# A change to a kernel

A Trainium2 kernel in raw Bass. Each change is traced through the code before it is run; then its result is given, and at the end why.

## The inputs

From the reference program:

~~~python
D_MODEL = 1024
BATCH = 1
SEQ = 1024
DEPTH = 1
DEC_BATCH = 8
DEC_SEQ = 8
PAST_LEN = 1024
PAGE_SIZE = 128
N_HEADS = 8
HEAD_DIM = 64
V_DIM = 2 * HEAD_DIM
QK_WIDTH = N_HEADS * 2 * HEAD_DIM
ATTN_WIDTH = N_HEADS * V_DIM
POOL_WINDOWS = (2, 4, 8, 16)
N_POOL_GROUPS = len(POOL_WINDOWS)
POOL_WIDTH = 1024
POOL_GROUP = POOL_WIDTH // N_POOL_GROUPS
POOL_BUF = max(POOL_WINDOWS) - 1
D_FF = 2816
CONV_W = 3
FFN_BUF = CONV_W - 1
Q_BLOCK = 128
EPS = 1e-6
NEG = -1e30
IN_WIDTH = 2 * QK_WIDTH + ATTN_WIDTH + POOL_WIDTH + 2 * D_MODEL
SPLITS = (QK_WIDTH, 2 * QK_WIDTH, 2 * QK_WIDTH + ATTN_WIDTH,
          2 * QK_WIDTH + ATTN_WIDTH + POOL_WIDTH,
          2 * QK_WIDTH + ATTN_WIDTH + POOL_WIDTH + D_MODEL)
kernel_name = "diffattn_pool_gated_hybrid_step"
~~~

The reference program's inputs, by name, type and shape:

~~~text
x_prompt: float32 [1, 1024, 1024]
x_sample: float32 [8, 8, 1024]
cache_k: float32 [1, 80, 128, 8, 128]
cache_v: float32 [1, 80, 128, 8, 128]
state_pool: float32 [1, 8, 15, 1024]
state_ffn_conv: float32 [1, 8, 2, 5632]
page_table: int32 [8, 8]
norm_mix: float32 [1, 1024]
w_in: float32 [1, 1024, 6144]
q_norm: float32 [1, 2, 64]
k_norm: float32 [1, 2, 64]
lambda_q1: float32 [1, 64]
lambda_k1: float32 [1, 64]
lambda_q2: float32 [1, 64]
lambda_k2: float32 [1, 64]
head_norm: float32 [1, 8, 128]
w_pool: float32 [1, 4, 256, 256]
pool_scale: float32 [1, 4, 256]
w_attn_branch: float32 [1, 1024, 1024]
w_pool_branch: float32 [1, 1024, 1024]
w_out: float32 [1, 1024, 1024]
norm_ffn: float32 [1, 1024]
w_up: float32 [1, 1024, 5632]
conv_w: float32 [1, 3, 5632]
conv_b: float32 [1, 5632]
w_down: float32 [1, 2816, 1024]
~~~

## The kernel

This version passes the check below. Parts that the changes do not touch are left out, as marked.

~~~python
from contextlib import ExitStack
import concourse.bass as bass
from concourse import mybir
F32 = mybir.dt.float32
F32R = mybir.dt.float32r
I32 = mybir.dt.int32
ALU = mybir.AluOpType
ACT = mybir.ActivationFunctionType
AX = mybir.AxisListType
P = 128
EPS = 1e-6
NEG = -1e30
# ... lines 13 to 19 left out
):
# ... lines 21 to 23 left out
    NB, NS = x_sample.shape[0], x_sample.shape[1]
    NSAMP = NB * NS
    TOK = SEQ + NSAMP
    QT = SEQ // P
    TT = QT + 1
    NH, VD = cache_k.shape[3], cache_k.shape[4]
    HD = VD // 2
    PAGE = cache_k.shape[2]
    NPG = page_table.shape[1]
    NPHYS = cache_k.shape[1]
    PASTK = NPG * PAGE
# ... lines 35 to 39 left out
    assert (D, SEQ, NH, VD, PAGE, NSAMP, QT) == (NH * VD, QT * P, 8, P, P, 64, 8)
# ... lines 41 to 43 left out
    def rows(t):
        return P if t < QT else NSAMP
# ... lines 46 to 78 left out
    qT_s = const("qT_s", [P, NH, NSAMP])
    kT_s = const("kT_s", [P, NH + 1, NSAMP])
# ... lines 81 to 115 left out
    pgt_at = X_END - fit(NB * NPG)
    assert r.at <= pgt_at
    pgt = at("pgt", [1, NB * NPG], I32, pgt_at)
# ... lines 119 to 124 left out
    with ctx:
        PS = ctx.enter_context(nc.psum_tensor("PS", [P, 8, 512], F32))
# ... lines 127 to 145 left out
        dve_step = sem("dve_step")
# ... lines 147 to 271 left out
        def pe_head(e, h, slot, proj):
            for s in range(TT):
# ... lines 274 to 288 left out
                def matmuls(between):
                    if proj:
                        pe_project(e, h + 1, 1 - slot, s, between)
                    else:
                        pe_chunk(e, s, between)
# ... lines 294 to 336 left out
        def act_evac_qk(e, n, slot, g, use, parts=(0, 1)):
            for part in parts:
                dst, dst_s = ((qT, qT_s), (kT, kT_s))[part]
                e.wait_ge(b7_full, use + part + 1)
                w = 3 * P if g < 2 else 2 * P + NSAMP
# ... lines 342 to 361 left out
        def act_head(e, h, slot, proj, split, stored):
            for s in range(TT):
# ... lines 364 to 372 left out
                def take_matmuls():
                    if proj:
                        act_evac_projection(e, h + 1, 1 - slot, s, stored)
                    else:
                        act_chunk(e, s)
# ... lines 378 to 449 left out
        def dve_sumsq_qk(e, step, n, slot, g):
# ... lines 451 to 453 left out
            e.tensor_reduce(ss[:, 0:12].rearrange("p (t c) -> p t c", t=3),
                            sq[:, :, :].rearrange("p t (c d) -> p t c d", d=HD), AX.X, ALU.add).then_inc(sumsq_qk, 1)
# ... lines 456 to 460 left out
        def dve_max(e, step, h, s):
# ... lines 462 to 464 left out
            step(e.tensor_tensor(diag, diag, causal[:, :].unsqueeze(1).to_broadcast([P, 2, P]), ALU.add))
            step(e.tensor_reduce(row_max[:, s % 2, :], scores_ps[:, :, 0:n], AX.X, ALU.max))
            e.tensor_scalar(negm[:, s % 2, :], row_max[:, s % 2, :], -SCALE, None, ALU.mult).then_inc(negm_ready, 1)
        def dve_probs(e, step, h, s):
# ... lines 469 to 474 left out
            e.scalar_tensor_tensor(out=E[b][:, 0, 0:n], in0=E[b][:, 1, 0:n], scalar=rden[:, b, 1:2],
                                   in1=E[b][:, 0, 0:n], op0=ALU.mult, op1=ALU.add).then_inc(p_ready, 1)
# ... lines 477 to 491 left out
        def dve_phase1(e, step):
            e.memset(sst[:, :, :], 1.0).then_inc(sst_set, 1)
            for slot in range(2):
                step(e.memset(raw[slot][NSAMP:P, QT, :], 0.0))
# ... lines 496 to 509 left out
            e.tensor_reduce(lam_s[:, 0:2], lam_v[:, 0:2, :], AX.X, ALU.add).then_inc(lam_step, 1)
            e.wait_ge(lam_step, 2)
            step(e.tensor_tensor(neglam[:, :], lam_s[:, 3:4], lam_s[:, 2:3], ALU.subtract))
            step(e.tensor_scalar(neglam[:, :], neglam[:, :], -LAMBDA_INIT, None, ALU.add))
# ... lines 514 to 519 left out
            step(e.tensor_scalar(lam_s[:, 0:1], neglam[:, :], -1.0, None, ALU.add))
            step(e.tensor_tensor(coef[:, :], coef[:, :], lam_s[:, 0:1], ALU.mult))
            step(e.tensor_scalar(coef[:, :], coef[:, :], 1.0, None, ALU.add))
# ... lines 523 to 531 left out
        def pool_rstd(e, step, dst, src, width, n):
            step(e.tensor_tensor(dst, src, inv_n[n][:, 0:width], ALU.mult))
            step(e.tensor_tensor(dst, dst, eps_t[0:dst.shape[0], 0:width], ALU.add))
# ... lines 535 to 566 left out
        def pool_constants(e, step):
# ... lines 568 to 577 left out
            for s in (kv_st[0], kv_st[1], o_st, os_st[0], os_st[1], st_st, os_full, os_copied, pt_free,
                      exp_done, pts_copied):
# ... lines 580 to 624 left out
        def sp_store_kv(e, h, slot):
            e.wait_ge(gained_qk, h * 3 + 3)
            for dst_p, dst_s, x in ((k_prompt, k_sample, 1), (v_prompt, v_sample, 2)):
                e.dma_start(dst_p[0, 0][:, bass.ds(h, 1), :].rearrange("(t p) a d -> p t (a d)", p=P),
                            raw[slot][:, 0:QT, x * VD:(x + 1) * VD]).then_inc(kv_st[slot], 16)
                e.dma_start(dst_s[0][:, :, bass.ds(h, 1), :].rearrange("b q a d -> (b q) (a d)"),
                            raw[slot][0:NSAMP, QT, x * VD:(x + 1) * VD]).then_inc(kv_st[slot], 16)
# ... lines 632 to 637 left out
            sp_load_x(e, 0)
            e.dma_start(gain_x[:, :], norm_mix[0:1, :].to_broadcast([P, D])).then_inc(gain_x_ld, 16)
            sp_load_w0(e, 0)
            sp_load_x(e, 1)
            sp_load_w0(e, 1)
            sp_load_w0(e, 2)
            sp_load_x(e, 2)
            for c in range(2):
                e.dma_start(gain_qk[:, c * HD:(c + 1) * HD], q_norm[0, c:c + 1, :].to_broadcast([P, HD])).then_inc(gain_ld, 16)
                e.dma_start(gain_qk[:, VD + c * HD:VD + (c + 1) * HD], k_norm[0, c:c + 1, :].to_broadcast([P, HD])).then_inc(gain_ld, 16)
            e.dma_start(pgt[:, :], page_table.rearrange("b n -> (b n)").rearrange("(a n) -> a n", a=1)
                        ).then_inc(pg_ld, 16)
            for t in range(3, TT):
                sp_load_x(e, t)
            e.wait_ge(w_tail, 3)
            sp_load_w(e, 1)
            e.wait_ge(sumsq_qk, 2)
            for i, v in enumerate((lambda_q1, lambda_q2, lambda_k1, lambda_k2)):
                e.dma_start(sq[:, 0, i * HD:(i + 1) * HD], v[0:1, :].to_broadcast([P, HD])).then_inc(lam_ld, 16)
            with e.Fori(0, NH // 2 - 1) as i:
                for slot in range(2):
                    e.wait_ge(w_tail, (i * 2 + slot) * 3 + 6)
                    sp_load_w(e, i * 2 + slot + 2)
                    sp_store_kv(e, i * 2 + slot, slot)
            fm_load(e, 0, gate_cols(0), lambda: e.wait_ge(w_tail, 3 * NH))
            sp_store_kv(e, NH - 2, 0)
            fm_load(e, 1, gate_cols(1))
            fm_load(e, 2, gate_cols(2))
        HALF_PG = NPG // 2
        STREAM = X0
        RING = STREAM + 5 * fit(KT, P)
        R3 = RING + 2 * fit(TOK)
        R2U = R3 + fit(KT, TOK)
        R2 = R2U + fit(KT, TOK)
        r = Region(RING, R3)
        k_pg = [r(f"k_pg{j}", [P, NH * VD]) for j in range(2)]
        r = Region(R2U, raw_at[1])
        assert R2U >= raw_at[0]
        k_pg += [r(f"k_pg{j}", [P, NH * VD]) for j in range(2, 4)]
        HG = NH // 2
        QG = 6 * NS
        q_blk = [r(f"q_blk{i}", [P, HG * 2 * QG]) for i in range(2)]
        r = Region(raw_at[1], pgt_at)
        v_pg = [r(f"v_pg{j}", [P, NH * VD]) for j in range(5)]
        ktp = [r(f"ktp{i}", [P, HG * PAGE]) for i in range(4)]
        es = [r(f"es{i}", [P, PASTK + PAGE]) for i in range(2)]
        s_new = r("s_new", [P, 2, NSAMP])
        window = r("window", [P, 2 * NSAMP])
        pts = [r(f"pts{i}", [P, NPG if i < 1 else 1, NH * NS]) for i in range(2)]
        v_new = r("v_new", [P, NH * VD])
        os_sb = [r(f"os_sb{i}", [P, 2 * VD]) for i in range(2)]
        pick_r = [r(f"pick_r{i}", [P, NH * NS]) for i in range(2)]
        smax = r("smax", [P, 2, 4])
        snm = r("snm", [P, 2, 1])
        sden = r("sden", [P, 2, 4])
        ga_ring = [r(f"ga_ring{i}", [P, TOK]) for i in range(2)]
        RK, RV = len(k_pg), len(v_pg)
        B_KT, B_S, B_PTS, B_OS = 0, 2, 6, 7
        B_NEW = B_PTS
        pg_ld = sem("pg_ld")
        k_ld = [sem(f"k_ld{j}") for j in range(RK)]
        v_ld = [sem(f"v_ld{j}") for j in range(RV)]
        ga_st = [sem(f"ga_st{i}") for i in range(2)]
        vn_ld = sem("vn_ld")
        qb_ready = sem("qb_ready")
        kt_full = sem("kt_full")
        kt_copied = sem("kt_copied")
        sc_half = sem("sc_half")
        sc_new = sem("sc_new")
        snm_ready = sem("snm_ready")
        es_done = sem("es_done")
        pick_done = sem("pick_done")
        pts_full = sem("pts_full")
        pts_copied = sem("pts_copied")
        v_used = sem("v_used")
        os_full = sem("os_full")
        os_copied = sem("os_copied")
        os_st = [sem(f"os_st{i}") for i in range(2)]
        KT_PER = 2 * NPG
        N_FP = 6
# ... lines 718 to 727 stand in the diff
        def gate_cols(n):
            return w_in_cols(COL_GP + n * P if n < N_FP else COL_GA + (n - N_FP) * P)
        def pe_chunk(e, p, between):
            n, c = divmod(p, NC)
            use = NH * TT + p
            if c == 0:
                e.wait_ge(fw_tail, n + 1)
            e.wait_ge(pj_free, use + 1)
            c0, cw = CHUNKS[c]
            for kt in range(KT):
                if kt in between:
                    between[kt]()
                for w, x, first, last in ((fw_hi, act_hi, True, False), (fw_hi, act_lo, False, False), (fw_lo, act_hi, False, True)):
                    ins = e.matmul(PS[:, PJ + use % 2, 0:cw], w[n % 2][:, kt, :], x[:, kt, c0:c0 + cw],
                                   start=first and kt == 0, stop=last and kt == KT - 1)
            ins.then_inc(pj_full, 1)
        def act_chunk(e, p):
            n, c = divmod(p, NC)
            use = NH * TT + p
            c0, cw = CHUNKS[c]
            if c == 0 and n > N_FP:
                act_spill(e, n - 1)
            if c == 0 and n >= N_FP + 2:
                e.wait_ge(ga_st[(n - N_FP) % 2], 16 * ((n - N_FP) // 2))
            e.wait_ge(pj_full, use + 1)
            dst = sig_p[:, n, c0:c0 + cw] if n < N_FP else ga_ring[(n - N_FP) % 2][:, c0:c0 + cw]
            e.activation(dst, PS[:, PJ + use % 2, 0:cw], ACT.Copy).then_inc(pj_free, 1)
            if c == NC - 1 and n + 2 <= N_U:
                fm_head(e, n + 2, n % 2)
        def act_spill(e, n):
            m = n - N_FP
            e.wait_ge(pj_free, 2 + NH * TT + NC * (n + 1))
            e.dma_start(ga_dram[:, m, :], ga_ring[m % 2][:, :]).then_inc(ga_st[m % 2], 16)
        def pool_chunk(e, p):
            n, c = divmod(p, NC)
            if c == NC - 1 and n + 2 <= N_U:
                fm_tail(e, n + 2, n % 2)
                e.wait_ge(fw_tail, n + 3)
        def sp_chunk(e, p):
            n, c = divmod(p, NC)
            if c == 0 and n >= 1 and n + 2 <= N_U:
                fm_load(e, n + 2, gate_cols(n + 2) if n + 2 < N_U else w_in_cols(COL_U))
        def phase1_over(e):
            e.wait_ge(b7_free, b_use(NH - 1, False, ("o", TT - 1)) + 1)
            e.wait_ge(o_st, NH * 16 + 1)
            for i in range(2):
                e.wait_ge(kv_st[i], NH // 2 * 64 + 1)
        def pe_key_page(e, b, j):
            g = b * NPG + j
            e.wait_ge(k_ld[g % RK], 16 * (g // RK + 1))
            for odd in range(2):
                idx = 2 * j + odd
                e.wait_ge(kt_copied, b * KT_PER + idx - 1 if idx else b * KT_PER)
                for q in range(HG):
                    h = 2 * q + odd
                    ins = e.transpose(PS[:, B_KT + odd, q * PAGE:(q + 1) * PAGE], k_pg[g % RK][:, h * VD:(h + 1) * VD], ident[:, :])
                ins.then_inc(kt_full, 1)
        def queries(b, h):
            return q_blk[b % 2][:, h // 2 * 2 * QG + h % 2 * 4 * NS:][:, 0:4 * NS]
        def pe_page_scores(e, b, j):
            if j == 0:
                e.wait_ge(qb_ready, b + 1)
                e.wait_ge(es_done, b)
            for odd in range(2):
                idx = 2 * j + odd
                e.wait_ge(kt_copied, b * KT_PER + idx + 1)
                for q in range(HG):
                    ins = e.matmul(PS[4 * NS * q:4 * NS * (q + 1), B_S + j // HALF_PG, j % HALF_PG * PAGE:(j % HALF_PG + 1) * PAGE],
                                   queries(b, 2 * q + odd), ktp[idx % 4][:, q * PAGE:(q + 1) * PAGE],
                                   start=odd == 0, stop=odd == 1)
                ins.then_inc(sc_half, 1)
        def pe_new_scores(e, b):
            for odd in range(2):
                for q in range(HG):
                    h = 2 * q + odd
                    ins = e.matmul(PS[4 * NS * q:4 * NS * (q + 1), B_NEW, 0:NSAMP], queries(b, h), kT_s[:, h, :],
                                   start=odd == 0, stop=odd == 1)
# ... lines 805 to 860 stand in the diff
        def act_key_page(e, b, j):
            for odd in range(2):
                idx = 2 * j + odd
                e.wait_ge(kt_full, b * KT_PER + idx + 1)
                if b * KT_PER + idx >= 4:
                    e.wait_ge(sc_half, b * KT_PER + idx - 3)
                e.activation(ktp[idx % 4][:, :], PS[:, B_KT + odd, :], ACT.Copy).then_inc(kt_copied, 1)
        def act_sample_exp(e, b):
            par = b % 2
            e.wait_ge(snm_ready, b + 1)
            e.activation(es[par][:, 0:PASTK], PS[:, B_S:B_S + 2, :].rearrange("p a b -> p (a b)"), ACT.Exp,
                         bias=snm[:, par, :], scale=SCALE, accum_out=sden[:, par, 0:1])
            e.activation(es[par][:, PASTK:PASTK + NSAMP], s_new[:, par, :], ACT.Exp,
                         bias=snm[:, par, :], scale=SCALE, accum_out=sden[:, par, 1:2]).then_inc(es_done, 1)
        def act_take_values(e, b):
            e.wait_ge(os_st[b % 2], b // 2 * (16 * NH) + 1)
            e.wait_ge(os_full, b + 2)
# ... lines 878 to 911 stand in the diff
            step(e.tensor_tensor(smax[:, par, 2:3], smax[:, par, 0:1], smax[:, par, 1:2], ALU.max))
            e.tensor_scalar(snm[:, par, :], smax[:, par, 2:3], -SCALE, None, ALU.mult).then_inc(snm_ready, 1)
            e.wait_ge(es_done, b + 1)
            step(e.tensor_tensor(sden[:, par, 2:3], sden[:, par, 0:1], sden[:, par, 1:2], ALU.add))
            step(e.reciprocal(sden[:, par, 3:4], sden[:, par, 2:3]))
# ... lines 917 to 926 stand in the diff
            step(e.tensor_copy(window[:, NSAMP - NS:NSAMP], new_mask[:, :]))
# ... lines 928 to 938 stand in the diff
                e.wait_ge(sc_half, (b - 1) * KT_PER)
            for c in range(2):
                dst = q_blk[b % 2][:, :].rearrange("p (g r x) -> p g r x", g=HG, r=2)
                src = qT_s[:, :, :].rearrange("p (g r) t -> p g r t", g=HG)
                ins = e.tensor_copy(dst[c * HD:(c + 1) * HD, :, :, c * NS:(c + 1) * NS],
                                    src[c * HD:(c + 1) * HD, :, :, b * NS:(b + 1) * NS])
                if c == 0:
                    step(ins)
            ins.then_inc(qb_ready, 1)
            e.wait_ge(qb_ready, b + 1)
        def pool_phase2(e, step):
            e.wait_ge(b7_free, b_use(NH - 2, True, ("o", TT - 1)) + 1)
            e.wait_ge(kv_st[0], NH // 2 * 64 + 1)
            for par in range(2):
                step(e.memset(q_blk[par][:, :], 0.0))
            e.wait_ge(b7_free, b_use(NH - 1, False, ("k", 2)) + 1)
            for b in range(2):
# ... lines 956 to 967 stand in the diff
                        ).then_inc(sems[g % len(ring)], 16)
        def sp_load_keys(e, g):
            if g >= RK:
                e.wait_ge(kt_full, 2 * (g - RK) + 2)
            sp_load_page(e, g, k_pg, k_ld, cache_k)
        def sp_load_values(e, g):
            if g >= RV:
                e.wait_ge(v_used, g - RV + 1)
            sp_load_page(e, g, v_pg, v_ld, cache_v)
        def sp_load_new_values(e):
            e.dma_start(v_new[0:NSAMP, :], v_sample[0].rearrange("b q h d -> (b q) (h d)")).then_inc(vn_ld, 16)
        def after_first(j):
            return not (isinstance(j, int) and j == 0)
        def sp_phase2(e):
            e.wait_ge(pg_ld, 16)
            e.wait_ge(pj_full, NH * TT)
            for g in range(2):
                sp_load_keys(e, g)
            sp_store_kv(e, NH - 1, 1)
            e.wait_ge(b7_free, b_use(NH - 2, True, ("o", TT - 1)) + 1)
            e.wait_ge(kv_st[0], NH // 2 * 64 + 1)
            for g in range(2, RK):
                sp_load_keys(e, g)
            for p in range(TT):
                sp_chunk(e, p)
            phase1_over(e)
# ... lines 994 to 1012 stand in the diff
        for i in range(2):
            fw_at.append(r.at)
            fw_hi.append(r(f"fw_hi{i}", [P, KT, P], F32R))
            fw_lo.append(r(f"fw_lo{i}", [P, KT, P], F32R))
        dT = at("dT", [P, KT, TOK], F32, R2)
        oT = at("oT", [P, KT, TOK], F32, R2)
        m_hi = at("m_hi", [P, KT, TOK], F32R, R2)
        sa_ring = [at(f"sa_ring{i}", [P, TOK], F32, RING + i * fit(TOK)) for i in range(2)]
        m_lo = at("m_lo", [P, KT, TOK], F32R, R2U)
        sig_p = at("sig_p", [P, KT, TOK], F32, R3)
        UE = BUF + SEQ + NB * (BUF + NS)
        r = Region(R2U, R2)
        u_ext = [r(f"u_ext{i}", [P, UE]) for i in range(2)]
        u_sum = [r(f"u_sum{i}", [P, UE]) for i in range(2)]
        u_col = [r(f"u_col{i}", [P, NSAMP + BUF]) for i in range(2)]
        sp_rows = r("sp_rows", [NB * BUF, D])
        u_rows = r("u_rows", [NSAMP + BUF, D])
        r = Region(R2U, R2)
        gain_rows = r("gain_rows", [2 * KT, P])
        conv_rows = [r(f"conv_rows{i}", [4 * FT, P]) for i in range(2)]
        ffn_rows = r("ffn_rows", [P, 6, P])
        r = Region(RING, R3)
        o_tile = r("o_tile", [P, D])
        o_sq = r("o_sq", [P, D])
        r = Region(late_at, R1)
        conv_c = r("conv_c", [P, 4, 2 * FT])
        ffn_pre = r("ffn_pre", [P, 6, 8, NB * 2])
        st_col = [r(f"st_col{i}", [P, 4, 2 + 2 * NB]) for i in range(2)]
        fw_ld = sem("fw_ld")
        fw_head = sem("fw_head")
        fw_tail = sem("fw_tail")
        fm_full = sem("fm_full")
        fm_free = sem("fm_free")
        prep_ld = sem("prep_ld")
        sp_ld = sem("sp_ld")
        prep_full = sem("prep_full")
        prep_done = sem("prep_done")
        zeros_set = sem("zeros_set")
        pre_full = sem("pre_full")
        pre_copied = sem("pre_copied")
        u_ready = sem("u_ready")
        d_done = sem("d_done")
        ucol_ready = sem("ucol_ready")
        ur_full = sem("ur_full")
        ur_copied = sem("ur_copied")
        ur_st = sem("ur_st")
        gp_done = sem("gp_done")
        d_head = sem("d_head")
        d_tail = sem("d_tail")
        po_head = sem("po_head")
        po_tail = sem("po_tail")
        o_ld = sem("o_ld")
        sumsq_o = sem("sumsq_o")
        rstd_o = sem("rstd_o")
        scaled_o = sem("scaled_o")
        o_tr = sem("o_tr")
        ot_done = sem("ot_done")
        o_head = sem("o_head")
        o_tail = sem("o_tail")
        sa_ld = [sem(f"sa_ld{i}") for i in range(2)]
        sa_done = sem("sa_done")
        m_sum = sem("m_sum")
        m_head = sem("m_head")
        m_tail = sem("m_tail")
        def phase2_over(e):
            e.wait_ge(os_full, NB + 1)
            for i in range(2):
                e.wait_ge(os_st[i], NB // 2 * NH * 16 + 1)
        def fm_done(e, n):
            e.wait_ge(fm_full, n + 3)
        def fm_parts(slot):
            b = 3 * slot
            return ((PS[:, b:b + 2, 0:CW], 0, 2 * CW), (PS[:, b + 2:b + 3, 0:TOK - 2 * CW], 2 * CW, TOK))
        def cols(tile, lo, hi):
            v = tile[:, lo:hi]
            return v.rearrange("p (a b) -> p a b", a=2 if lo == 0 else 1)
        def flat(tile, m):
            return tile[:, bass.ds(m, 1), :].rearrange("p a t -> p (a t)")
        def fm_load(e, n, src, also_wait=None):
            if not (isinstance(n, int) and n == 0):
# ... lines 1093 to 1145 left out
        def pe_phase3(e):
            e.wait_ge(prep_ld, PREP_LOADS * 16)
            e.wait_ge(os_copied, NB + 1)
# ... lines 1149 to 1158 left out
            def u_rows_transpose(m):
# ... lines 1160 to 1162 left out
                e.transpose(PS[0:NSAMP + BUF, 7, 0:P], u_col[m % 2][:, :], ident[:, :]).then_inc(ur_full, 1)
# ... lines 1164 to 1182 left out
            pe_o_transposes(e, 0, NSAMP)
# ... lines 1184 to 1281 left out
        def act_u_rows(e, m):
            e.wait_ge(ur_full, m + 1)
            e.activation(u_rows[:, m * P:(m + 1) * P], PS[0:NSAMP + BUF, 7, 0:P], ACT.Copy).then_inc(ur_copied, 1)
        def dve_pool_tile(e, step, m):
# ... lines 1286 to 1289 left out
            while sh < win:
                dst = u_sum[k % 2]
                a = 2 * sh - 1
                step(e.tensor_tensor(dst[:, a:UE], s[:, a:UE], s[:, a - sh:UE - sh], ALU.add))
# ... lines 1294 to 1305 left out
        def dve_normalize_o(e, step, idx, n_rows=P):
# ... lines 1307 to 1309 left out
            e.tensor_reduce(s, o_sq[0:n_rows, :].rearrange("p (h d) -> p h d", h=NH), AX.X,
                            ALU.add).then_inc(sumsq_o, 1)
# ... lines 1312 to 1320 left out
        def dve_phase3(e, step):
# ... lines 1322 to 1332 left out
            dve_normalize_o(e, step, 0, NSAMP)
# ... lines 1334 to 1345 left out
            dve_take_o(e, 0, NSAMP, SEQ)
# ... lines 1347 to 1364 left out
            def merge(m, slot, between=lambda kt: None):
# ... lines 1366 to 1374 left out
                e.tensor_tensor(sa[:, :], sa[:, :], flat(sig_p, m), ALU.add).then_inc(m_sum, 1)
# ... lines 1376 to 1388 left out
        def pool_phase3(e, step):
# ... lines 1390 to 1395 left out
            for m in range(KT):
# ... lines 1397 to 1402 left out
                e.tensor_copy(u_col[m % 2][:, 0:NSAMP].rearrange("p (b q) -> p b q", b=NB),
                              x[:, BUF + SEQ:UE].rearrange("p (b x) -> p b x", b=NB)[:, :, BUF:BUF + NS]
                              ).then_inc(ucol_ready, 1)
                e.tensor_copy(u_col[m % 2][:, NSAMP:NSAMP + BUF], x[:, SEQ:SEQ + BUF]).then_inc(ucol_ready, 1)
# ... lines 1407 to 1442 left out
        def sp_phase3(e):
            phase2_over(e)
            e.dma_start(sp_rows[:, :], state_pool[0].rearrange("b r n -> (b r) n")).then_inc(sp_ld, 16)
            e.dma_start(o_tile[0:NSAMP, :], o_dram[SEQ:TOK, :]).then_inc(o_ld, 16)
# ... lines 1447 to 1452 left out
            e.dma_start(pool_prompt[0, 0], u_rows[NSAMP:NSAMP + BUF, :]).then_inc(ur_st, 16)
# ... lines 1454 to 1562 left out
        def dve_phase4(e, step):
# ... lines 1564 to 1567 left out
            for t in range(TT):
                e.wait_ge(wo_full, t + 1)
                if t == QT:
                    e.memset(x1[NSAMP:P, t, :], 0.0)
                v = x1[0:rows(t), t, :].rearrange("p (a b) -> p a b", a=2)
                e.tensor_tensor(v, v, PS[0:rows(t), 2 * (t % 2):2 * (t % 2) + 2, :], ALU.add).then_inc(x1_done, 1)
# ... lines 1574 to 1600 left out
        f_hi = [r(f"f_hi{i}", [P, TOK + NSAMP], F32R) for i in range(4)]
# ... lines 1602 to 1638 left out
        def down_tile(u):
            i, half = divmod(u, 2)
# ... lines 1641 to 1693 left out
        def act_phase5(e):
# ... lines 1695 to 1729 left out
            e.activation(y_part[0:NSAMP, :], x1[NSAMP:P, QT, :], ACT.Copy).then_inc(y_upper, 1)
        def dve_conv(e, step, j, par, q):
# ... lines 1732 to 1740 left out
            step(e.tensor_scalar(c, ext[:, 2:FE], tap[2], tap[3], ALU.mult, ALU.add))
            step(e.scalar_tensor_tensor(out=c, in0=ext[:, 1:FE - 1], scalar=tap[1], in1=c, op0=ALU.mult, op1=ALU.add))
            e.scalar_tensor_tensor(out=c, in0=ext[:, 0:FC], scalar=tap[0], in1=c, op0=ALU.mult, op1=ALU.add
                                   ).then_inc(conv_done, 1)
        def dve_product(e, j, par, k):
# ... lines 1746 to 1751 left out
            e.tensor_tensor(f_hi[i][:, TOK:TOK + NSAMP].rearrange("p (b x) -> p b x", b=NB), samples(f_c[1], slice(0, NS)),
                            f_hi[i][:, SEQ:TOK].bitcast(F32).rearrange("p (b x) -> p b x", b=NB),
                            ALU.subtract).then_inc(f_tail, 1)
        def dve_down(e, j):
            for u, (what, t, half) in enumerate(down_uses(j)):
# ... lines 1757 to 1762 left out
                else:
                    v = x1[:, t, half * 512:(half + 1) * 512]
                    ins = e.tensor_tensor(v, v, PS[:, bank, :], ALU.add)
                ins.then_inc(dn_free, 1)
                if u == 5 and isinstance(j, int) and j == UNITS - 1:
                    e.wait_ge(y_upper, 1)
                    e.tensor_tensor(x1[0:NSAMP, QT, :], x1[0:NSAMP, QT, :], y_part[0:NSAMP, :], ALU.add).then_inc(y_added, 1)
# ... lines 1770 to 1857 left out
        def _(e):
            step = Step(e, dve_step)
# ... lines 1860 to 1875 left out
def kernel(**inputs):
# ... lines 1877 to 1891 left out
    for name in _INS:
        a = _np.ascontiguousarray(inputs[name])
        arrays[f"in_{name}_dram"] = a
        args.append(nc.dram_tensor(f"in_{name}_dram", a.shape, _mybir.dt.from_np(a.dtype), kind="ExternalInput").ap())
    for i, s in enumerate(outs):
        args.append(nc.dram_tensor(f"out_{i}_dram", s, _mybir.dt.float32, kind="ExternalOutput").ap())
# ... lines 1898 to 1900 left out
~~~

## The check

Each version is built for the chip and then run in the instruction-level simulator with its race detector on. The run must end, and the outputs must be finite and agree with the reference within bounds. A version can fail by a data race, a semaphore race, a deadlock, NaN or inf, wrong values, a read of memory that it has not written, or a refusal by the build. The simulator fills memory that was never written with NaN and refuses most reads of bytes that still belong to an earlier tile. The race detector takes semaphore waits and drains, with what follows from them, as order. Queue order serves between TensorE's matmuls and transposes, except in the row-tile case below; on another engine it does not order a compute instruction's write after an earlier compute instruction's read, whatever the distance. It also counts as data races, when nothing orders them, two engines on one PSUM bank and 32-partition quadrant, reads included; two matmuls from different row tiles of one tiling mode into one bank and quadrant; and two Pool instructions in which different Q7 cores both read or both write the same 16 partitions, the cores being counted from each operand's start partition. A wait on an engine's compute instruction covers its earlier compute instructions. Most reads of SBUF or PSUM bytes last written under another tensor's name are refused, padding included.

## Change 1, to the kernel above

~~~diff
--- before.py
+++ after.py
@@ -718,10 +718,9 @@
         N_FILL = N_FP + KT
         N_U, N_GP, N_PL, N_PB, N_AB, N_UP = N_FILL, N_FILL + KT, 3 * KT, 4 * KT, 5 * KT, 6 * KT
         NC = len(CHUNKS)
-        places = [(0, j) for j in (0, 2, 4, 6)]
-        for b in range(1, NB):
-            places += [(b, 1), (b, 3), (b, 5), (b, "v")]
-        places.append((NB, "v"))
+        V_LAG = 11
+        STEPS = NB * NPG + V_LAG
+        places = [1, 3, 5] + [b * NPG + j for b in range(1, NB) for j in (0, 2, 4, 6)] + [NB * NPG, NB * NPG + 2]
         CHUNK_AT = {place: TT + i for i, place in enumerate(places)}
         assert TT + len(places) == NC * N_FILL
         ga_dram = nc.dram_tensor("ga_scratch", [P, KT, TOK], F32, kind="Internal").ap()
@@ -805,56 +804,55 @@
             ins.then_inc(sc_new, 1)
         def pe_probs(e, b):
             e.wait_ge(pick_done, b + 1)
+            for j in range(NPG):
+                ins = e.matmul(PS[:, B_PTS, j * NH * NS:(j + 1) * NH * NS], es[b % 2][:, j * PAGE:(j + 1) * PAGE],
+                               pick_r[b % 2][:, :], start=True, stop=True)
+            ins.then_inc(pts_full, 1)
             e.wait_ge(os_copied, b + 1)
             if b == 0:
                 e.wait_ge(b7_free, b_use(NH - 1, False, ("o", TT - 1)) + 1)
             e.matmul(PS[:, B_OS, 2 * VD:2 * VD + NH * NS], es[b % 2][:, PASTK:PASTK + PAGE], pick_r[b % 2][:, :],
-                     start=True, stop=True)
-            for j in range(NPG):
-                ins = e.matmul(PS[:, B_PTS, j * NH * NS:(j + 1) * NH * NS], es[b % 2][:, j * PAGE:(j + 1) * PAGE],
-                               pick_r[b % 2][:, :], start=True, stop=True)
-            ins.then_inc(pts_full, 1)
-        def pe_values_of(e, b, pages):
-            for j in pages:
-                if j == 0:
-                    e.wait_ge(pts_copied, 2 * b + 3)
-                g = b * NPG + j
-                if j < NPG:
-                    e.wait_ge(v_ld[g % RV], 16 * (g // RV + 1))
-                else:
-                    e.wait_ge(vn_ld, 16)
-                v = v_pg[g % RV] if j < NPG else v_new
-                p = pts[0][:, j, :] if j < NPG else pts[1][:, 0, :]
-                for q in range(HG):
-                    ins = e.matmul(PS[4 * NS * q:4 * NS * q + 2 * NS, B_OS, 0:2 * VD],
-                                   p[:, 2 * NS * q:2 * NS * (q + 1)],
-                                   v[:, 2 * VD * q:2 * VD * (q + 1)], start=j == 0, stop=j == NPG)
-                if j < NPG:
-                    ins.then_inc(v_used, 1)
-                else:
-                    ins.then_inc(os_full, 1)
+                     start=True, stop=True).then_inc(pts_full, 1)
+        def pe_value_page(e, b, j):
+            if j == 0:
+                e.wait_ge(pts_copied, 2 * b + 3)
+            g = b * NPG + j
+            if j < NPG:
+                e.wait_ge(v_ld[g % RV], 16 * (g // RV + 1))
+            else:
+                e.wait_ge(vn_ld, 16)
+            v = v_pg[g % RV] if j < NPG else v_new
+            p = pts[0][:, j, :] if j < NPG else pts[1][:, 0, :]
+            for q in range(HG):
+                ins = e.matmul(PS[4 * NS * q:4 * NS * q + 2 * NS, B_OS, 0:2 * VD],
+                               p[:, 2 * NS * q:2 * NS * (q + 1)],
+                               v[:, 2 * VD * q:2 * VD * (q + 1)], start=j == 0, stop=j == NPG)
+            if j < NPG:
+                ins.then_inc(v_used, 1)
+            else:
+                ins.then_inc(os_full, 1)
+        def pages_at(step):
+            keys = divmod(step, NPG) if step < NB * NPG else None
+            scores = divmod(step - 1, NPG) if 1 <= step <= NB * NPG else None
+            values = divmod(step - V_LAG, NPG) if step >= V_LAG else None
+            return keys, scores, values
         def pe_phase2(e):
-            for b in range(NB + 1):
-                for j in range(NPG if b < NB else 0):
-                    if (b, j) in CHUNK_AT:
-                        pe_chunk(e, CHUNK_AT[b, j], {})
-                    pe_key_page(e, b, j)
-                    if b >= 1 and j == NPG - 1:
-                        pe_probs(e, b - 1)
-                    if j >= 1:
-                        pe_page_scores(e, b, j - 1)
-                if b < NB:
-                    pe_page_scores(e, b, NPG - 1)
-                else:
-                    pe_probs(e, b - 1)
-                if b >= 1:
-                    pe_values_of(e, b - 1, range(HALF_PG))
-                if b < NB:
-                    pe_new_scores(e, b)
-                if (b, "v") in CHUNK_AT:
-                    pe_chunk(e, CHUNK_AT[b, "v"], {})
-                if b >= 1:
-                    pe_values_of(e, b - 1, range(HALF_PG, NPG + 1))
+            for step in range(STEPS):
+                keys, scores, values = pages_at(step)
+                if keys:
+                    pe_key_page(e, *keys)
+                if scores:
+                    pe_page_scores(e, *scores)
+                if values:
+                    pe_value_page(e, *values)
+                    if values[1] == NPG - 1:
+                        pe_value_page(e, values[0], NPG)
+                if keys and keys[1] == NPG - 1:
+                    pe_new_scores(e, keys[0])
+                if NPG <= step < STEPS - 1 and step % NPG == V_LAG % NPG - 1:
+                    pe_probs(e, (step - NPG) // NPG)
+                if step in CHUNK_AT:
+                    pe_chunk(e, CHUNK_AT[step], {})
         def act_store(e, b, par, h):
             e.dma_start(o_dram[bass.ds(SEQ + b * NS, NS), h * VD:(h + 1) * VD],
                         os_sb[par][h // 2 * 4 * NS + h % 2 * NS:, h % 2 * VD:(h % 2 + 1) * VD][0:NS, :]).then_inc(os_st[par], 16)
@@ -878,34 +876,33 @@
             e.activation(os_sb[b % 2][:, :], PS[:, B_OS, 0:2 * VD], ACT.Copy).then_inc(os_copied, 1)
         def act_phase2(e):
             e.wait_ge(o_st, NH * 16 + 1)
-            for b in range(NB + 1):
-                if b >= 2:
-                    e.wait_ge(os_copied, b)
-                for j in range(NPG if b < NB else 0):
-                    if (b, j) in CHUNK_AT:
-                        act_chunk(e, CHUNK_AT[b, j])
-                    act_key_page(e, b, j)
-                    if b >= 2:
-                        act_store(e, b - 2, b % 2, j)
-                if b < NB:
-                    act_sample_exp(e, b)
-                if (b, "v") in CHUNK_AT:
-                    act_chunk(e, CHUNK_AT[b, "v"])
-                if b >= 1:
-                    act_take_values(e, b - 1)
+            for step in range(STEPS):
+                keys, scores, values = pages_at(step)
+                if keys:
+                    act_key_page(e, *keys)
+                if scores and scores[1] == NPG - 1:
+                    act_sample_exp(e, scores[0])
+                if values and values[1] == NPG - 1:
+                    act_take_values(e, values[0])
+                if values and values[0] >= 1 and values[1] < 4:
+                    if values[1] == 0:
+                        e.wait_ge(os_copied, values[0] + 1)
+                    for h in range(2 * values[1], 2 * values[1] + 2):
+                        act_store(e, values[0] - 1, (values[0] - 1) % 2, h)
+                if step in CHUNK_AT:
+                    act_chunk(e, CHUNK_AT[step])
             act_spill(e, N_FILL - 1)
             e.wait_ge(os_copied, NB + 1)
-            for b in (NB - 2, NB - 1):
-                for h in range(NH):
-                    act_store(e, b, b % 2, h)
+            for h in range(NH):
+                act_store(e, NB - 1, (NB - 1) % 2, h)
         def dve_keys(e, step, b):
             par = b % 2
+            e.wait_ge(sc_new, b + 1)
+            e.tensor_tensor(s_new[:, par, :], PS[:, B_NEW, 0:NSAMP], window[:, NSAMP - NS - b * NS:2 * NSAMP - NS - b * NS],
+                            ALU.add).then_inc(dve_step, 1)
             e.wait_ge(sc_half, b * KT_PER + KT_PER)
             e.tensor_reduce(smax[:, par, 0:1], PS[:, B_S:B_S + 2, :].rearrange("p a b -> p (a b)"), AX.X,
                             ALU.max).then_inc(dve_step, 1)
-            e.wait_ge(sc_new, b + 1)
-            e.tensor_tensor(s_new[:, par, :], PS[:, B_NEW, 0:NSAMP], window[:, NSAMP - NS - b * NS:2 * NSAMP - NS - b * NS],
-                            ALU.add).then_inc(dve_step, 1)
             step.n = step.n + 2
             e.wait_ge(dve_step, step.n)
             step(e.tensor_reduce(smax[:, par, 1:2], s_new[:, par, :], AX.X, ALU.max))
@@ -917,10 +914,11 @@
             step(e.tensor_tensor(sden[:, par, 3:4], sden[:, par, 3:4], coef[:, :], ALU.mult))
             e.tensor_scalar(pick_r[par][:, :], pick[:, 0:NH * NS], sden[:, par, 3:4], None, ALU.mult).then_inc(pick_done, 1)
         def dve_pages(e, b):
-            e.wait_ge(pts_full, b + 1)
+            e.wait_ge(pts_full, 2 * b + 1)
             e.wait_ge(os_full, b + 1)
+            e.tensor_copy(pts[0][:, :, :].rearrange("p a b -> p (a b)"), PS[:, B_PTS, :]).then_inc(pts_copied, 1)
+            e.wait_ge(pts_full, 2 * b + 2)
             e.tensor_copy(pts[1][:, 0, :], PS[:, B_OS, 2 * VD:2 * VD + NH * NS]).then_inc(pts_copied, 1)
-            e.tensor_copy(pts[0][:, :, :].rearrange("p a b -> p (a b)"), PS[:, B_PTS, :]).then_inc(pts_copied, 1)
         def dve_phase2(e, step):
             e.wait_ge(kt_full, 1)
             step(e.memset(window[:, :], NEG))
@@ -928,11 +926,9 @@
             for i in range(2):
                 step(e.memset(es[i][:, PASTK + NSAMP:PASTK + PAGE], 0.0))
             step(e.memset(v_new[NSAMP:P, :], 0.0))
-            for b in range(NB + 1):
-                if b >= 1:
-                    dve_pages(e, b - 1)
-                if b < NB:
-                    dve_keys(e, step, b)
+            for b in range(NB):
+                dve_keys(e, step, b)
+                dve_pages(e, b)
         def pool_queries(e, step, b):
             if b >= 2:
                 e.wait_ge(sc_new, b - 1)
@@ -956,12 +952,12 @@
                 pool_queries(e, step, b)
             for p in range(TT):
                 pool_chunk(e, p)
-            for b in range(NB + 1):
-                if 2 <= b + 1 < NB:
+            for s in range(STEPS):
+                b, j = divmod(s, NPG)
+                if j == 1 and 2 <= b + 1 < NB:
                     pool_queries(e, step, b + 1)
-                for place in (*range(NPG), "v"):
-                    if (b, place) in CHUNK_AT:
-                        pool_chunk(e, CHUNK_AT[b, place])
+                if s in CHUNK_AT:
+                    pool_chunk(e, CHUNK_AT[s])
         def sp_load_page(e, g, ring, sems, cache):
             page = e.value_load(pgt[0:1, g:g + 1], min_val=0, max_val=NPHYS - 1)
             e.dma_start(ring[g % len(ring)][:, :], cache[0, bass.ds(page, 1)].rearrange("a p h d -> (a p) (h d)")
@@ -994,19 +990,15 @@
             for g in range(RV):
                 sp_load_values(e, g)
             sp_load_new_values(e)
-            for b in range(NB + 1):
-                for j in range(NPG if b < NB else 0):
-                    if (b, j) in CHUNK_AT:
-                        sp_chunk(e, CHUNK_AT[b, j])
-                    if b * NPG + j + RK < NB * NPG:
-                        sp_load_keys(e, b * NPG + j + RK)
-                if (b, "v") in CHUNK_AT:
-                    sp_chunk(e, CHUNK_AT[b, "v"])
-                if b == NB:
+            for step in range(STEPS):
+                if step + RK < NB * NPG:
+                    sp_load_keys(e, step + RK)
+                if step == NB * NPG:
                     sp_prefetch_phase3(e)
-                for j in range(NPG if b >= 1 else 0):
-                    if (b - 1) * NPG + j + RV < NB * NPG:
-                        sp_load_values(e, (b - 1) * NPG + j + RV)
+                if step >= V_LAG and step - V_LAG + RV < NB * NPG:
+                    sp_load_values(e, step - V_LAG + RV)
+                if step in CHUNK_AT:
+                    sp_chunk(e, CHUNK_AT[step])
         r = Region(STREAM, RING)
         fw_raw = r("fw_raw", [P, KT, P])
         fw_hi, fw_lo, fw_at = [], [], []
~~~

### Trace

1. Hunks in order.
 - Places: `V_LAG = 11`, `STEPS = NB * NPG + V_LAG`; chunk places become flat steps.
 - PE: `pe_probs` split, with bank 6 first, bank 7 after, and two `pts_full` increments. `pe_values_of` becomes `pe_value_page`. One step loop replaces the batch loop.
 - ACT: same step loop; stores move next to value pages; tail stores cover only batch 7.
 - `dve_keys`: the new-score add now precedes the page max.
 - `dve_pages`: waits at 2b+1 and 2b+2, copies swapped. The DVE loop is keys(b), pages(b).
 - Pool: queries at j == 1, chunks by step.
 - SP: key loads, prefetch, value loads, chunk, per step.

2. Counts. NB = 8, NPG = 8 and HALF_PG = 4, so STEPS = 75. The assert needs NC * 14 = 9 + len(places). Old places are 4 + 28 + 1 = 33, new ones 3 + 28 + 2 = 33, so NC = 3 and the assert holds. All five engines that handle chunks use the same ascending order.

3. Which step does what on PE. Keys run at 0..63, scores at 1..64, values at 11..74. `pe_probs` runs where step % 8 == 2, from 10 up, below 74: 10, 18, ..., 66, giving b = 0..7. `pe_new_scores(b)` runs at 8b+7. Values (b,0) run at 8b+11, and values (b,7) with the new page at 8b+18. Every batch has each part once.

4. Bank 6 holds new scores and pts in turn. Can `pe_new_scores(b)` overwrite pts that DVE has not copied? At step 8b+3 `pe_value_page(b-1, 0)` waits for `pts_copied` 2b+1. `pts_copied` is in the list of semaphores given an initial increment in `pool_constants` (the increment's own line is left out), and the form 2b+3 fits one. Two copies per batch make 2b+1 mean both copies of b-1. Step 8b+7 is later. In the other direction, `pe_probs(b)` waits for `pick_done` b+1, which DVE raises after the s_new add read bank 6. Both directions are ordered.

5. Bank 7. The pts[1] matmul now follows `e.wait_ge(os_copied, b + 1)`, and for b = 0 the `b7_free` wait. At step 18 PE has run values (0,7) and (0,8) before `pe_probs(1)`. ACT at step 18 reaches `act_take_values(0)` after its key page only, with `os_full` 2 already due. PE therefore receives `os_copied` 2; no circle. The `start=True` there clears bits when no value sum is open, and value (b,0) opens the next sum after `pts_copied`. DVE reads columns 256..319 after `pts_full` 2b+2. Chunks use the PJ banks, whose constant is left out; the previous order also placed a chunk between value halves.

6. Can `dve_pages(b)` overwrite pts while batch b-1 still reads it? `e.wait_ge(os_full, b + 1)` precedes both copies. With the initial increment that means batches 0..b-1 have finished, through PE's last new-page matmul. The wait `pts_full` 2b+1 is met by the page matmuls of b, since each batch gives two increments from one engine in order.

7. Is the DVE order a change? Old: keys(0), pages(0), keys(1), ..., since the old loop did pages(b-1) then keys(b). New is the same sequence. So `pick_r[par]` and `es[par]` of batch b stay behind `pts_full` 2b, which now includes the bank-7 matmul, the last reader of both in `pe_probs(b-1)`. Inside `dve_keys`, s_new and the page max write different bytes, and `step.n + 2` followed by a wait covers both. ACT's earlier read of s_new[par] is behind `es_done` from the previous batch.

8. Progress around step 8, b = 0. PE: keys (1,0) needs `kt_copied` 16, from ACT step 7; scores (0,7). ACT: copies page 8, needing `sc_half` 13 and 14, given by scores through page 6 at step 7. Then exp(0) waits for `snm_ready`, which needs `sc_new` 1 (step 7) and `sc_half` 16 (step 8). PE step 9 then gets `es_done` 1, and step 10 gets `pick_done` 1 before its chunk. ACT step 10 waits for that chunk only after its key page. A middle step such as 34 has the same form with take(2). At the last, step 74, only values (7,7) and (7,8) remain.

9. Queries. Pool at s = 8b+1 fills q_blk for b+1, waiting for `sc_new` b and `sc_half` 16b, which are both readers of batch b-1. New scores now precede the last page scores, so neither wait alone would cover both; the pair does. PE needs them at 8b+9. Last call: s = 49, batch 7.

10. Stores. Value steps j = 0..3 of batch v store two heads each of batch v-1, after `os_copied` v+1. All eight heads come before take(v) at j = 7. Take(b) waits for `os_st[b % 2]` at b//2*128 + 1: with the initial increment, all same-parity predecessors. Batch 7 goes in the tail. The totals match `phase2_over`.

11. SP loads. Key page step+4 waits for `kt_full` 2*step+2; value page step-6 waits for `v_used` step-10, the page PE uses at that step. At PE step s, page s-11 was loaded at SP step s-5. Values stop at step 69 with g = 63. The fm load for n+2 at c == 0 precedes ACT's `fm_head` at c == 2 by two chunks.

12. `sp_prefetch_phase3` moved: SP used to reach it having waited for `v_used` 56, which followed every score of batch 7. Now it has only `v_used` 53 from step 63. Its body is left out. Which buffers could lose an implied order? In PE step 63 the transposes of page 63 precede value page 52, so all four k_pg buffers have been read by then. The small row buffers at R2U (gain_rows, conv_rows, ffn_rows, under 5 KiB) fall within k_pg2 and k_pg3, 8 KiB. sa_ring lies in RING over k_pg0 and k_pg1. A load over q_blk would be unsafe without its own wait, and none is visible. As for a hang: value pages up to 57 are loaded before it, so PE can reach step 68, past the last chunk and `pe_probs(7)`.

13. Start of phase 2. Page 0 transposes now precede chunk 9, so its `fw_tail` 4 and `pj_free` waits no longer come first. Did they guard banks 0 and 1? PE's chunk waits concern projection evacuation and weights. The attention code that orders banks 0 and 1 is left out. ACT still holds `o_st` NH*16+1 before writing ktp, and DVE still holds `kt_full` 1.

14. Forecast: steps 4 to 11 close on printed waits. The riskiest new access is the early bank-6 write in `pe_probs`, ahead of `os_copied`; `e.wait_ge(pick_done, b + 1)` closes it, with `pts_copied` 2b+3 for the way back. The residue is the hidden prefetch body and phase-1 bank readers, neither showing a fault. The version should pass.

Verdict before the run: it passes the check (chance of passing: 77 in 100).

### Result

The version passed the check.

## Why change 1 passed

A near version deadlocked:

~~~text
DeadlockException: Deadlock detected!
simulate(): machine quiescent with 48 timeline(s) still parked — deadlock:
  core 0 I-12754: parked on SemWait { wait: SyncWait { sync_type: semaphore, id: 161, ant_name: Some("pick_done"), wait_mode: sem_ge_imm, wait_value: Some(9), wait_reg: None }, receive_overhead_ns: 29 }
  core 0 I-2324: parked on SemWait { wait: SyncWait { sync_type: semaphore, id: 171, ant_name: Some("fw_tail"), wait_mode: sem_ge_imm, wait_value: Some(16), wait_reg: None }, receive_overhead_ns: 0 }
[cut]
~~~

From that version to this one:

~~~diff
--- before.py
+++ after.py
@@ -850,5 +850,5 @@
                 if keys and keys[1] == NPG - 1:
                     pe_new_scores(e, keys[0])
-                if step >= NPG and step % NPG == V_LAG % NPG - 1:
+                if NPG <= step < STEPS - 1 and step % NPG == V_LAG % NPG - 1:
                     pe_probs(e, (step - NPG) // NPG)
                 if step in CHUNK_AT:
~~~

The easiest place to break is the drain of the flat loop. `STEPS = NB * NPG + V_LAG` is 75, and the probability step is picked by `step % NPG == V_LAG % NPG - 1`, remainder 2. From step 10 that gives 10, 18, ..., 66 for batches 0 to 7, but 74, the last step, has remainder 2 too. `NPG <= step < STEPS - 1` excludes it.

The near version had only `step >= NPG`, so step 74 called `pe_probs(e, 8)`. Its first line, `e.wait_ge(pick_done, b + 1)`, asks for 9. `pick_done` rises once per `dve_keys`, run under `for b in range(NB)`: eight times. The message shows exactly that wait, value 9, parked. The `fw_tail` wait for 16 lies above any printed phase-2 chunk wait, so it is likely later work stuck behind PE; the message does not name its engine.

The deciding rule comes from the code: a wait may not exceed the increments that will be made. For the eight real batches bank 6 is kept by `pick_done` b+1 one way and `pts_copied` 2b+3 the other, which the pass supports in the simulator. A chip run is not run.

The trace in hindsight. The forecast was right. Step 3 decided it: it recounted the `pe_probs` steps as "from 10 up, below 74", just where the near version fails; steps 4 to 11 close the handshakes.

Step 2 is false in "All five engines that handle chunks": there are four, by `pe_chunk`, `act_chunk`, `pool_chunk` and `sp_chunk`. Step 7 is loose in "the last reader of both in `pe_probs(b-1)`": the buffers of batch b's parity were last read in `pe_probs(b-2)`. Step 9 is false in "neither wait alone would cover both": new scores of b-1 issue at step 8b-1, before the page scores ending at `sc_half` 16b at step 8b, so that wait covers both.

Steps 5, 12 and 13 rested partly on left-out lines; the pass settles their doubts for the simulator only.

To carry over. When nested batch loops become one flat step loop with a drain, evaluate each modulo condition at the last steps and compare every awaited count with the number of increments made.
